# A change to a kernel

A Trainium2 kernel in Tile. Each change is traced through the code before it is run; then its result is given, and at the end why.

## The inputs

From the reference program:

~~~python
D_MODEL = 1024
BATCH = 1
SEQ = 512
DEPTH = 2
DEC_BATCH = 8
DEC_SEQ = 8
PAST_LEN = 2048
PAGE_SIZE = 128
N_EVEN = (DEPTH + 1) // 2
N_ODD = DEPTH // 2
RMS_EPS = 1e-6
D_FF = 4 * D_MODEL
D_A = D_MODEL // 2
DH_A = 64
H_A = D_A // DH_A
BRANCHES = ((128, 1), (512, 4), (2048, 16))
WINDOW = max(w for w, _ in BRANCHES)
ATTN_QBLK = 128
D_B = D_MODEL - D_A
CH_B = 16
G_B = D_B // CH_B
P_B = 64
D_INNER = 2 * D_MODEL
P_C = 64
H_C = D_INNER // P_C
G_C = 4
J_C = H_C // G_C
N_C = 128
CONV_K = 4
CONV_DIM = D_INNER + 2 * G_C * N_C
SSD_CHUNK = 128
kernel_name = 'hybrid_dilated_s5_ssd_decoder_step'
~~~

The reference program's inputs, by name, type and shape:

~~~text
x_prompt: float32 [1, 512, 1024]
x_sample: float32 [8, 8, 1024]
cache_k: float32 [1, 8, 2048, 8, 64]
cache_v: float32 [1, 8, 2048, 8, 64]
state_s5: float32 [1, 8, 32, 64, 2]
state_conv: float32 [1, 8, 3, 3072]
state_ssm: float32 [1, 8, 32, 64, 128]
norm_mix_pre: float32 [2, 1024]
norm_mix_post: float32 [2, 1024]
norm_mlp_pre: float32 [2, 1024]
norm_mlp_post: float32 [2, 1024]
w_mlp_up: float32 [2, 1024, 4096]
w_mlp_down: float32 [2, 4096, 1024]
w_in_even: float32 [1, 1024, 2048]
w_out_even: float32 [1, 1024, 1024]
s5_lambda_re: float32 [1, 32, 64]
s5_lambda_im: float32 [1, 32, 64]
s5_log_dt: float32 [1, 32]
s5_b_re: float32 [1, 32, 64, 16]
s5_b_im: float32 [1, 32, 64, 16]
s5_c_re: float32 [1, 32, 16, 64]
s5_c_im: float32 [1, 32, 16, 64]
s5_d: float32 [1, 32, 16]
s5_w_glu: float32 [1, 512, 512]
s5_b_glu: float32 [1, 512]
w_in_odd: float32 [1, 1024, 5152]
conv_w: float32 [1, 4, 3072]
conv_b: float32 [1, 3072]
dt_bias: float32 [1, 32]
a_log: float32 [1, 32]
d_skip: float32 [1, 32]
gnorm_w: float32 [1, 2048]
w_out_odd: float32 [1, 2048, 1024]
~~~

## The kernel

This version passes the check below. Parts that the changes do not touch are left out, as marked.

~~~python
import math
from contextlib import ExitStack
import numpy as np
import concourse.bass as bass
import concourse.tile as tile
from concourse import mybir
F32 = mybir.dt.float32
F32R = mybir.dt.float32r
ACTF = mybir.ActivationFunctionType
ALU = mybir.AluOpType
AX = mybir.AxisListType
PSUM = bass.MemoryType.PSUM
DRAM = bass.MemoryType.DRAM
D_MODEL, SEQ, DB, DS, PAST = 1024, 512, 8, 8, 2048
TS = DB * DS
T = SEQ + TS
HALF = T // 2
HV = ((0, HALF), (HALF, T))
D_FF = 4096
H_A, DH = 8, 64
G_B, P_B, CH = 32, 64, 16
NCH5 = DB + SEQ // 8
D_INNER, H_C, P_C, G_C, N_C = 2048, 32, 64, 4, 128
CONV_DIM = D_INNER + 2 * G_C * N_C
# ... lines 25 to 27 left out
KEYS = np.array([p for p in range(PAST - 512) if p % 16 < DS] + list(range(PAST - 512, PAST)))
NKT = len(KEYS) // 128
# ... lines 30 to 40 left out
def _constants():
# ... lines 42 to 51 left out
    new = []
    for pair in range(4):
        b2, t2 = np.arange(64)[None, :] // 8, np.arange(64)[None, :] % 8
# ... lines 55 to 77 left out
def host_inputs(x):
# ... lines 79 to 94 left out
    ck, cv = f("cache_k")[0][:, KEYS], f("cache_v")[0][:, KEYS]
# ... lines 96 to 102 left out
    st = f("state_s5")[0].transpose(1, 2, 0, 3)
# ... lines 104 to 110 left out
    col = lambda n: np.pad(np.tile(f(n)[0], 3), (0, 32))[:, None]
# ... lines 112 to 118 left out
OUTS = {
    "yT": (8, 128, T),
    "kT": (4, 128, T),
    "vT": (4, 128, T),
    "s5": (128, 2, 16, 9),
# ... lines 124 to 127 left out
def unpack(r):
    y = r["yT"].reshape(D_MODEL, T).T
    k = r["kT"].reshape(512, T).T
    v = r["vT"].reshape(512, T).T
    c = np.ascontiguousarray
    hd = (H_A, DH)
    s5 = r["s5"].reshape(2, P_B, 2, 16, 9).transpose(4, 3, 0, 1, 2).reshape(9, G_B, P_B, 2)
    cv = r["conv"].reshape(128, 24, 9, 3).transpose(2, 3, 1, 0).reshape(9, 3, CONV_DIM)
    sp = r["ssm_p"].transpose(0, 2, 1).reshape(1, 1, H_C, P_C, N_C)
    ss = r["ssm_s"].transpose(1, 0, 3, 2).reshape(1, DB, H_C, P_C, N_C)
    return (
        c(y[:SEQ].reshape(1, SEQ, D_MODEL)), c(y[SEQ:].reshape(DB, DS, D_MODEL)),
        c(k[:SEQ].reshape((1, 1, SEQ) + hd)), c(v[:SEQ].reshape((1, 1, SEQ) + hd)),
        c(s5[:1][None]), c(cv[:1][None]), c(sp),
# ... lines 142 to 153 stand in the diff
        return f"{s}_{self.n}"
    def mmps(self, name="mm"):
        return self.psp.tile([128, 512], F32, tag="mm", name=self.nm(name), bufs=PS_MM)
# ... lines 157 to 165 stand in the diff
            v = t.rearrange("p (a b c) -> p a b c", a=shape[0], b=shape[1])
        self.nc.sync.dma_start(v, src)
        return v
    def act_tile(self, dt=F32):
        return self.per.tile([128, 8, T], dt, tag="act", name=self.nm("act"), bufs=3)
    def split_tile(self):
        return self.act_tile(F32R), self.act_tile(F32R)
    def act(self, out, in_, func, **kw):
        return self.nc.scalar.activation(out, in_, func, **kw)
    def copy_a(self, out, in_, **kw):
        return self.nc.scalar.activation(out, in_, ACTF.Identity, **kw)
    def project(self, w, order, kchunk, evac, preloaded=None):
# ... lines 178 to 180 left out
        for m, _ in order:
            left[m] = left.get(m, 0) + 1
        for m, hf in order:
            lo, hi = HV[hf]
            if m not in blocks:
                blocks[m] = [self.block(w[m, g], (8, 128)) for g in range(kg)]
            ps = self.mmps("project")
            for g in range(kg):
                for c in range(8):
                    self.nc.tensor.matmul(
                        ps[:, : hi - lo], blocks[m][g][:, c, :], kchunk(g * 8 + c)[:, lo:hi],
                        start=(g == 0 and c == 0), stop=(g == kg - 1 and c == 7),
                    )
            left[m] -= 1
            if not left[m]:
                del blocks[m]
# ... lines 197 to 209 stand in the diff
                if m not in parts:
                    parts[m] = self.split_block(src(m))
                wh, wl = parts[m]
                lo, hi = HV[hf]
                ps = self.mmps("project3")
                out = ps[:, : hi - lo]
                for c in range(8):
                    xh, xl = kchunk(c)
                    self.nc.tensor.matmul(out, wh[:, c, :], xh[:, lo:hi], start=(c == 0), stop=False)
# ... lines 219 to 227 stand in the diff
        w = hi - lo
        ps = self.axps("rstd1")
        n = len(srcs)
# ... lines 231 to 237 stand in the diff
            elif pool and i < n - 1:
                nc.gpsimd.tensor_tensor(acc[:, :w], acc[:, :w], sq[:, :w], ALU.add)
            else:
                if acc is not None:
# ... lines 242 to 248 stand in the diff
    def nw(self, kind, layer, c):
        i = (kind * 2 + layer) * 8 + c
        return self.normw[:, i:i + 1]
    def scaled(self, out, in_, wcol, r):
        self.nc.vector.scalar_tensor_tensor(out, in_, wcol, r, op0=ALU.mult, op1=ALU.mult)
    def post_then_pre(self, m, h, hf, post, pre):
        nc, x = self.nc, self.x
        sl = slice(*HV[hf])
        r = self.rstd([m[:, c, sl] for c in range(8)], D_MODEL, hf)
        for c in range(8):
            self.scaled(m[:, c, sl], m[:, c, sl], self.nw(*post, c), r)
            eng = nc.gpsimd if c % 3 == 1 else nc.vector
            eng.tensor_tensor(x[:, c, sl], x[:, c, sl], m[:, c, sl], ALU.add)
        if pre is None:
            return
        r = self.rstd([x[:, c, sl] for c in range(8)], D_MODEL, hf)
        if isinstance(h, tuple):
            self.norm_split(x, h, hf, pre, r)
        else:
            for c in range(8):
                self.scaled(h[:, c, sl], x[:, c, sl], self.nw(*pre, c), r)
# ... lines 270 to 276 stand in the diff
        nc, per, a = self.nc, self.per, self.a
        self.ident = per.tile([128, 128], F32, name="ident")
        self.normw = per.tile([128, 64], F32, name="normw")
        self.ones = per.tile([128, 128], F32, name="ones")
        self.eps = per.tile([128, 1], F32, name="eps")
        nc.vector.memset(self.ones, 1.0)
        nc.vector.memset(self.eps, EPS)
        nc.sync.dma_start(self.ident, a["ident"])
    def even(self):
        nc, tc, a, per = self.nc, self.tc, self.a, self.per
        nE = 1280 + 256 + 17 + 64 + 16
        x0 = self.act_tile()
        with ExitStack() as es:
            ev = es.enter_context(tc.tile_pool(name="ev", bufs=1))
            self.ev = ev
            for hf in range(2):
                for c in range(8):
                    nc.sync.dma_start(x0[:, c, slice(*HV[hf])], a["xT"][c][:, slice(*HV[hf])])
# ... lines 295 to 298 left out
            self.ce = ev.tile([128, nE], F32, name="ce")
            nc.sync.dma_start(self.ce, a["ce"])
            h = self.split_tile()
            for hf in range(2):
                sl = slice(*HV[hf])
                r = self.rstd([x0[:, c, sl] for c in range(8)], D_MODEL, hf, pool=False)
                self.norm_split(x0, h, hf, (0, 0), r)
            self.s5_small()
            qk = self.act_tile()
            vt = ev.tile([128, 4, 512], F32, name="vt")
            vs = ev.tile([64, 512], F32, name="vs")
            ud = self.drp.tile([8, 512, NCH5], F32, name="ud")
            tmp = {}
            def evac(m, hf, ps):
                lo, hi = HV[hf]
                if m < 4:
                    self.copy_a(qk[:, m, lo:hi], ps, scale=DH ** -0.5)
                elif m < 8:
                    nc.vector.tensor_copy(qk[:, m, lo:hi], ps)
                    if hf:
# ... lines 319 to 331 stand in the diff
                                ps[:, :8 * n].rearrange("p (j t) -> p j t", t=8))
                    if hf:
                        self.copy_a(u[:, :, 0:8].rearrange("p t j -> p j t"),
                                    ps[:, SEQ - lo:].rearrange("p (j t) -> p j t", t=8))
# ... lines 336 to 372 stand in the diff
        for e in range(2):
            strips.append(ev.tile([128, 512], F32, tag="strip", name=self.nm("strip"), bufs=2))
            nc.sync.dma_start(strips[e], a["strips"][2 * c + e])
        for qb in range(4):
            nk = (qb + 1) * 128
# ... lines 378 to 384 stand in the diff
                nc.vector.tensor_tensor_reduce(out=p[:, :nk], in0=ps[:, :nk], in1=strips[e][:, 512 - nk:], scale=-1.0,
# ... lines 386 to 393 stand in the diff
                pts.append(pt)
                if e:
                    nc.vector.tensor_copy(pt[:, :nk], pt_ps[:, :nk])
                else:
                    self.copy_a(pt[:, :nk], pt_ps[:, :nk])
            for kb in range(qb + 1):
                for e in range(2):
# ... lines 401 to 420 stand in the diff
                                         tile_position=(0, 32 * c))
                width += 256
            if i == nbank - 1:
                for b2 in range(2):
                    for c in range(4):
# ... lines 426 to 452 stand in the diff
            if full < n:
                eng(pt[:TS, full * 128:n * 128], ps[:TS, full * 128:n * 128])
# ... lines 455 to 464 stand in the diff
                        nc.tensor.matmul(ops[32 * c:32 * c + 32, b2 * 128:b2 * 128 + 128],
# ... lines 466 to 487 stand in the diff
        v.tensor_scalar(k, k, MAGIC, None, ALU.subtract)
        v.scalar_tensor_tensor(t, k, -TWO_PI_HI, t, op0=ALU.mult, op1=ALU.add)
        v.scalar_tensor_tensor(t, k, -TWO_PI_LO, t, op0=ALU.mult, op1=ALU.add)
        v.tensor_scalar(t, t, PI_LO, -PI_LO, ALU.min, ALU.max)
    def s5_small(self):
        nc, ev = self.nc, self.ev
# ... lines 494 to 501 left out
        kvec, self.mvec, i16 = self.ce[:, o:o + 17], self.ce[:, o + 17:o + 81], self.ce[0:16, o + 81:o + 97]
# ... lines 503 to 507 left out
        ang = ev.tile([128, 2, 16, 17], F32, tag="q4", name="ang", bufs=NQ4)
        angk = ev.tile([128, 2, 16, 17], F32, tag="q4", name="angk", bufs=NQ4)
        kb = kvec.unsqueeze(1).to_broadcast([128, 16, 17])
        mag = ev.tile([128, 16, 17], F32, tag="q4", name="mag", bufs=NQ4)
        tt(mag, ar.unsqueeze(2).to_broadcast([128, 16, 17]), kb, ALU.mult)
        tt(ang[:, 0], th.unsqueeze(2).to_broadcast([128, 16, 17]), kb, ALU.mult)
# ... lines 514 to 525 left out
        nr, den, fr, fi, t1 = (sm(n, [16]) for n in ("nr", "den", "fr", "fi", "t1"))
# ... lines 527 to 540 left out
        b_in = ev.tile([128, 2, 16, 16], F32, tag="q4", name="b_in", bufs=NQ4)
        nc.sync.dma_start(b_in.rearrange("p r g c -> p (r g c)"), self.a["pe"][:, 852:])
        bb = sm("bb", [2, 16, 16])
        t2 = ev.tile([128, 16, 16], F32, tag="q4", name="t2", bufs=NQ4)
# ... lines 545 to 559 left out
    def s5_mats(self, qd):
        nc, ev = self.nc, self.ev
        g0 = qd * 4
        gs = slice(g0, g0 + 4)
        tt, pt = nc.vector.tensor_tensor, nc.gpsimd.tensor_tensor
        cl = ev.tile([128, 2, 4, 9, 16], F32, tag="cl", name=self.nm("cl"), bufs=1)
# ... lines 566 to 568 left out
        t1 = t2 = ev.tile([128, 4, 9, 16], F32, tag="q4", name=self.nm("tmp"), bufs=NQ4)
        f = lambda t: t.rearrange("p a b c -> p (a b c)")
        tt(cl[:, 0], cr, lr, ALU.mult)
        pt(t1, ci, li, ALU.mult)
        tt(cl[:, 0], cl[:, 0], t1, ALU.subtract)
        tt(cl[:, 1], cr, li, ALU.mult)
        pt(t2, ci, lr, ALU.mult)
        nc.vector.scalar_tensor_tensor(f(cl[:, 1]), f(cl[:, 1]), -1.0, f(t2), op0=ALU.mult, op1=ALU.subtract)
        bp = ev.tile([128, 2, 4, 8, 16], F32, tag="q4", name=self.nm("bp"), bufs=NQ4)
        tmp = ev.tile([128, 2, 512], F32, tag="q4", name=self.nm("tmp"), bufs=NQ4)
        t1, t2 = (tmp[:, i].rearrange("p (a b c) -> p a b c", a=4, b=8) for i in range(2))
        sh = [128, 4, 8, 16]
        br, bi = (self.bb[:, i, gs, :].unsqueeze(2).to_broadcast(sh) for i in range(2))
        lr, li = (x[:, gs, 9:17].unsqueeze(3).to_broadcast(sh) for x in (self.LR, self.LI))
        tt(bp[:, 0], br, lr, ALU.mult)
        pt(t1, bi, li, ALU.mult)
        tt(bp[:, 0], bp[:, 0], t1, ALU.subtract)
# ... lines 586 to 597 stand in the diff
            rows = slice(e * 64, e * 64 + 64)
            for gp in range(4):
                for ri in range(2):
                    nc.tensor.matmul(ps[0:16, gp * 128:gp * 128 + 128], self.bb[rows, ri, g0 + gp, :],
                                     cl[rows, ri, gp, 0:8, :].rearrange("p a b -> p (a b)"), start=(ri == 0), stop=(ri == 1))
            self.copy_a(hs.rearrange("p (a e) b -> p e a b", e=2)[:, e], ps[0:16].rearrange("p (a b) -> p a b", a=4))
        di = ev.tile([16, 8, 16], F32, tag="di", name=self.nm("di"), bufs=1)
        tt(di, self.s5d[:, 8 * qd:8 * qd + 8].unsqueeze(2).to_broadcast([16, 8, 16]), self.i16.unsqueeze(1).to_broadcast([16, 8, 16]), ALU.mult)
        tt(hs[:, :, 0:16], hs[:, :, 0:16], di, ALU.add)
# ... lines 607 to 612 stand in the diff
        tt(rot[:, 0], self.mvec.unsqueeze(1).to_broadcast(sh), self.thr[:, gs].unsqueeze(2).to_broadcast(sh), ALU.mult)
        nc.gpsimd.tensor_scalar(rot[:, 1], rot[:, 0], math.pi / 2, 0.0, ALU.add, ALU.add)
        fr = rot.rearrange("p a b c -> p (a b c)")
        self.reduce_angle(fr, rk)
        self.act(fr, fr, ACTF.Sin)
        r8 = ev.tile([128, 4, 64], F32, tag="r8", name=self.nm("r8"), bufs=1)
        nc.gpsimd.tensor_copy(r8, self.R8[:, gs].unsqueeze(2).to_broadcast(sh))
        nc.gpsimd.memset(r8[:, :, 0:1], 0.0)
        return cl, bct, tm, rot, r8
    def s5_load(self, ud):
        u = self.ev.tile([128, 32, NCH5], F32, name="u")
        gl = self.ev.tile([128, 4, 8, NCH5], F32, name="gl")
        for tau in range(8):
            self.nc.sync.dma_start(u[tau * 16:tau * 16 + 16], ud[tau].rearrange("(g c) j -> c g j", c=16))
        return u, gl
    def s5(self, u, gl_):
# ... lines 629 to 635 stand in the diff
            for ri in range(2):
                ps = self.axps("s51")
                for gp in range(4):
                    for e in range(2):
                        rows = slice(e * 64, e * 64 + 64)
                        nc.tensor.matmul(ps[rows, gp * 72:gp * 72 + 72], bct[:, ri, gp * 128 + e * 64:gp * 128 + e * 64 + 64],
                                         u[:, 8 * qd + 2 * gp + e, :], start=True, stop=True)
                self.copy_a(x[:, ri].rearrange("p a b -> p (a b)"), ps[:, :288])
            w = ev.tile([128, 4, 4, 64], F32, tag="q4", name=self.nm("w"), bufs=NQ4)
            sn, cs = rot[:, 0], rot[:, 1]
            xr, xi = x[:, 0, :, 8:], x[:, 1, :, 8:]
            tt(w[:, 0], xr, cs, ALU.mult)
            pt(w[:, 2], xi, sn, ALU.mult)
            tt(w[:, 0], w[:, 0], w[:, 2], ALU.add)
            tt(w[:, 1], xi, cs, ALU.mult)
            pt(w[:, 3], xr, sn, ALU.mult)
# ... lines 652 to 654 left out
            for ri in range(2):
                nc.vector.tensor_tensor_scan(f3(z[:, ri]), f3(r8), f3(w[:, ri]), 0.0, ALU.mult, ALU.add)
            ss = ev.tile([128, 2, 4, NCH5 + 1], F32, tag="s5s", name=self.nm("s5s"), bufs=1)
            zr, zi = z[:, 0], z[:, 1]
            tt(ss[:, 0, :, 9:], zr, cs, ALU.mult)
            pt(w[:, 2], zi, sn, ALU.mult)
            tt(ss[:, 0, :, 9:], ss[:, 0, :, 9:], w[:, 2], ALU.subtract)
            tt(ss[:, 1, :, 9:], zr, sn, ALU.mult)
            pt(w[:, 3], zi, cs, ALU.mult)
# ... lines 664 to 668 left out
            nc.gpsimd.tensor_copy(so[:, :, gs, 0:1], ss[:, :, :, NCH5:])
            l8r, l8i = (t[:, gs, 8:9].to_broadcast([128, 4, 8]) for t in (self.LR, self.LI))
            q = ev.tile([128, 4, 4, 8], F32, tag="s5q", name=self.nm("s5q"), bufs=1)
            pt(q[:, 0], self.h0r[:, gs, :], l8r, ALU.mult)
            pt(q[:, 1], self.h0i[:, gs, :], l8i, ALU.mult)
            pt(q[:, 2], self.h0r[:, gs, :], l8i, ALU.mult)
            pt(q[:, 3], self.h0i[:, gs, :], l8r, ALU.mult)
            pt(q[:, 0], q[:, 0], q[:, 1], ALU.subtract)
# ... lines 677 to 682 stand in the diff
                rows = slice(e * 64, e * 64 + 64)
                for gp in range(4):
                    gl = 2 * gp + e
                    out = ps[:NCH5, gp * 128:gp * 128 + 128]
                    nc.tensor.matmul(out, u[:, 8 * qd + gl, :], tm[:, gl, :], start=True, stop=False)
                    for ri in range(2):
                        nc.tensor.matmul(out, ss[rows, ri, gp, 0:NCH5], cl[rows, ri, gp, 1:9, :].rearrange("p a b -> p (a b)"),
                                         start=False, stop=(ri == 1))
# ... lines 691 to 701 stand in the diff
        gf = gl.rearrange("p f t j -> p f (t j)")
        for mp in range(2):
            wb = self.block(a["w_glu"][mp].rearrange("p m k n -> p (m k) n"), (8, 128))
            for m2 in range(2):
                m = 2 * mp + m2
                for th in range(2):
                    ps = self.mmps("s5_glu")
                    for c in range(4):
                        nc.tensor.matmul(ps[:, :288], wb[:, m2 * 4 + c, :], gf[:, c, th * 288:th * 288 + 288], start=(c == 0), stop=(c == 3))
                    sg = ev.tile([128, 4, NCH5], F32, tag="sg", name=self.nm("sg"), bufs=2)
                    self.act(sg.rearrange("p a b -> p (a b)"), ps[:, :288], ACTF.Tanh, scale=0.5, bias=self.bglu[:, m:m + 1])
                    nc.gpsimd.tensor_scalar(sg, sg, 0.5, 0.5, ALU.mult, ALU.add)
                    ts = slice(4 * th, 4 * th + 4)
                    nc.vector.tensor_tensor(sg, sg, gl[:, m, ts], ALU.mult)
                    for part in range(2):
                        tok = slice(0, SEQ) if part == 0 else slice(SEQ, T)
                        src = sg[:, :, 8:] if part == 0 else sg[:, :, 0:8]
                        oh, ol = (t[:, 4 + m, tok].rearrange("p (j t) -> p t j", t=8)[:, ts] for t in o)
                        self.split_into(oh, ol, src)
    def out_proj_even(self, o):
        m = self.act_tile()
        w = self.a["w_out_e"]
        def evac(i, hf, ps):
            self.copy_a(m[:, i, slice(*HV[hf])], ps)
        self.project3(lambda i: w[i, 0], [[(i, 0), (i, 1)] for i in range(6)] + [[(6, 0), (7, 0), (6, 1), (7, 1)]],
                      lambda c: (o[0][:, c, :], o[1][:, c, :]), evac)
        return m
    def mlp(self, layer, h, mx):
# ... lines 730 to 733 left out
        for seg in range(4):
            a2 = {}
            def up(i, hf, ps):
                sl = slice(*HV[hf])
# ... lines 738 to 743 left out
            first = 8 * seg
# ... lines 745 to 751 left out
            def down(i, hf, ps):
                sl = slice(*HV[hf])
# ... lines 754 to 762 left out
    def odd(self, h, late):
        nc, tc, a, per = self.nc, self.tc, self.a, self.per
        tt, pt, v = nc.vector.tensor_tensor, nc.gpsimd.tensor_tensor, nc.vector
        stt = nc.vector.scalar_tensor_tensor
        with ExitStack() as es:
            od = es.enter_context(tc.tile_pool(name="od", bufs=1))
# ... lines 769 to 771 left out
            d0 = od.tile([96, T], F32, tag="cv", name="d0", bufs=NCV)
# ... lines 773 to 783 left out
            dtr = od.tile([96, T], F32, tag="cv", name="dtr", bufs=NCV)
            xs, bc, raws = {}, {}, {}
            def conv_tile(m, raw, out):
                acc = od.tile([128, 600], F32, tag="cv", name=self.nm("cacc"), bufs=NCV)
# ... lines 788 to 790 left out
                th = od.tile([128, 600], F32, tag="cv", name=self.nm("cth"), bufs=NCV)
# ... lines 792 to 795 left out
            def raw_evac(m, hf, ps):
                lo, hi = HV[hf]
                if hf == 0:
                    raw = raws[m] = od.tile([128, 603], F32, tag="cv", name=self.nm("raw"), bufs=NCV)
# ... lines 800 to 811 left out
            def evac(mt, hf, ps):
                sl = slice(*HV[hf])
                if mt < 16:
                    th = od.tile([128, HALF], F32, tag="cv", name=self.nm("zth"), bufs=NCV)
# ... lines 816 to 827 left out
                else:
                    key = ("B" if m < 20 else "C", (m - 16) % 4)
                    bc[key] = od.tile([128, T], F32, tag=key[0], name=self.nm(key[0]), bufs=1 if key[0] == "B" else 2)
# ... lines 831 to 833 left out
            def proj(mts, lead=False):
                order = [(m, hf) for m in mts for hf in range(2)]
                if lead:
                    order = [(m, hf) for hf in range(2) for m in mts]
                self.project(w, order, hc, evac)
            def dt_proj():
# ... lines 840 to 842 left out
                for hf in range(2):
                    sl = slice(*HV[hf])
# ... lines 845 to 849 left out
                big = lambda n: od.tile([96, T], F32, tag="cv", name=self.nm(n), bufs=NCV)
# ... lines 851 to 885 left out
                tot = od.tile([32, 32, 12], F32, tag="cv", name="tot", bufs=NCV)
# ... lines 887 to 911 left out
            for part in range(2):
                def evac_o(i, hf, ps, part=part):
                    sl = slice(*HV[hf])
# ... lines 915 to 918 left out
                if part == 0:
                    order = [(i, hf) for i in range(8) for hf in range(2)]
                else:
                    order = [(i, hf) for i in range(6) for hf in range(2)] + [(6, 0), (7, 0), (6, 1), (7, 1)]
                self.project(wo[:, part:part + 1], order, lambda c, part=part: gn[part][:, c, :], evac_o)
        return m
    def ssd_group(self, g, bt, ct, xg, acs, tok, et, mask_p, mask_s, blk, dsk, gnw, gnc):
        nc, a, od = self.nc, self.a, self.od
        tt, pt, v = nc.vector.tensor_tensor, nc.gpsimd.tensor_tensor, nc.vector
# ... lines 928 to 931 left out
        ps = self.axps("ssd_group1")
        for c in range(4):
            sl = slice(c * 128, c * 128 + 128)
            nc.tensor.matmul(ps[:, sl], bt[:, sl], ct[:, sl], start=True, stop=True)
        tt(cb, ps.rearrange("p (c l) -> p c l", c=4), mask_p.unsqueeze(1).to_broadcast([128, 4, 128]), ALU.mult)
        ps = self.axps("ssd_group2")
        nc.tensor.matmul(ps[:64, :64], bt[:, SEQ:], ct[:, SEQ:], start=True, stop=True)
        tt(cbs, ps[:64, :64], mask_s, ALU.mult)
        ps = self.axps("ssd_group3")
# ... lines 941 to 944 left out
        ps = self.axps("ssd_group4")
# ... lines 946 to 949 left out
        st = od.tile([128, 3, 512], F32, tag="st", name=self.nm("st"), bufs=1)
        fin = od.tile([128, 512], F32, tag="t2", name=self.nm("fin"), bufs=NT2)
        xws = od.tile([64, 512], F32, tag="xws", name=self.nm("xws"), bufs=1)
        for c in range(5):
# ... lines 954 to 964 left out
            ps = self.axps("ssd_group6")
            nc.tensor.matmul(ps, btk[:, c, :], xw, start=True, stop=True)
            if c == 0:
                self.copy_a(st[:, 0, :], ps)
            else:
                dec = et[:, hs, c:c + 1].to_broadcast([128, 8, 64])
                sc = st[:, c, :] if c < 3 else fin
                pt(sc.rearrange("p (h d) -> p h d", h=8), st[:, c - 1, :].rearrange("p (h d) -> p h d", h=8), dec, ALU.mult)
                tt(sc, sc, ps, ALU.add)
        nc.sync.dma_start(a["ssm_p"][g], fin)
        aps = self.axps("ssd_group7")
        for j in range(8):
            nc.tensor.matmul(aps[:, j * 64:j * 64 + 64], self.ident[0:32, 8 * g + j:8 * g + j + 1].to_broadcast([32, 128]),
                             acs[0:32, SEQ:], start=True, stop=True)
# ... lines 979 to 981 left out
        msf = ms.rearrange("p a b -> p (a b)")
        v.tensor_scalar(msf, msf, 0.0, None, ALU.min)
        self.act(msf, msf, ACTF.Exp)
        tt(ms, ms, cbs.unsqueeze(1).to_broadcast([64, 8, 64]), ALU.mult)
# ... lines 986 to 992 stand in the diff
                             start=(j < 2), stop=False, skip_group_check=True)
        for b2 in range(DB // 2):
            hb = self.block(a["h0"][g][b2], (2, 512))
            for i in range(2):
                b = 2 * b2 + i
                for j in range(8):
                    rows = slice((j % 2) * 64, (j % 2) * 64 + 64)
                    col = (j // 2) * 64 + b * 8
                    nc.tensor.matmul(ys[rows, col:col + 8], hb[:, i, j * 64:j * 64 + 64], ces[:, j, b * 8:b * 8 + 8],
                                     start=False, stop=(b == DB - 1 and j >= 6), skip_group_check=True)
                ps = self.axps("ssd_group9")
# ... lines 1004 to 1006 left out
                pt(hn.rearrange("p (h d) -> p h d", h=8), hb[:, i, :].rearrange("p (h d) -> p h d", h=8), dec, ALU.mult)
                tt(hn, hn, ps, ALU.add)
                nc.sync.dma_start(a["ssm_s"][g, b], hn)
        for i in range(4):
            ft = 4 * g + i
            yp = self.accps("ssd_group10")
            for e in range(2):
                hd = 8 * g + 2 * i + e
                rows = slice(e * 64, e * 64 + 64)
                cols = slice((2 * i + e) * 64, (2 * i + e) * 64 + 64)
                ap_ = self.axps("ssd_group11")
                nc.tensor.matmul(ap_, self.ident[0:32, hd:hd + 1].to_broadcast([32, 128]), acs[0:32, 0:SEQ], start=True, stop=True)
# ... lines 1019 to 1024 left out
                ce = od.tile([128, 512], F32, tag="t2", name=self.nm("ce_"), bufs=NT2)
                self.act(ce, ap_, ACTF.Exp)
                pt(ce[:, 128:], ce[:, 128:], ct[:, 128:SEQ], ALU.mult)
                for c in range(4):
                    out = yp[rows, c * 128:c * 128 + 128]
                    nc.tensor.matmul(out, xd[:, c, cols], mt[:, c, :], start=True, stop=(c == 0))
                    if c:
                        nc.tensor.matmul(out, st[:, c - 1, cols], ce[:, c * 128:c * 128 + 128], start=False, stop=True)
            y = xg[:, i, :]
            stt(y[:, :SEQ], y[:, :SEQ], dsk[:, ft:ft + 1], yp, op0=ALU.mult, op1=ALU.add)
            stt(y[:, SEQ:], y[:, SEQ:], dsk[:, ft:ft + 1], ys[:, i * 64:i * 64 + 64], op0=ALU.mult, op1=ALU.add)
            gt = gnc(ft)
            stt(gt, y, 0.5, gt, op0=ALU.mult, op1=ALU.mult)
        for hf in range(2):
            sl = slice(*HV[hf])
            r = self.rstd([gnc(4 * g + i)[:, sl] for i in range(4)], D_INNER // G_C, hf)
            for i in range(4):
                t = gnc(4 * g + i)[:, sl]
                self.scaled(t, t, gnw[:, 4 * g + i:4 * g + i + 1], r)
    def run(self):
        nc, tc, a = self.nc, self.tc, self.a
# ... lines 1046 to 1051 stand in the diff
        m = self.out_proj_even(o)
        h = self.split_tile()
        for hf in range(2):
            self.post_then_pre(m, h, hf, (1, 0), (2, 0))
        with tc.tile_pool(name="mx0", bufs=1) as mx:
# ... lines 1057 to 1060 left out
        m = self.odd(h, late)
        h = self.split_tile()
        for hf in range(2):
            self.post_then_pre(m, h, hf, (1, 1), (2, 1))
        with tc.tile_pool(name="mx1", bufs=1) as mx:
            m = self.mlp(1, h, mx)
            for hf in range(2):
                sl = slice(*HV[hf])
# ... lines 1069 to 1087 stand in the diff
def kernel(**inputs):
    import concourse.bacc as bacc
    from concourse.bass_utils import run_bass_kernel_spmd
    arrays = host_inputs(inputs)
    nc = bacc.Bacc("TRN2", target_bir_lowering=False, num_devices=1)
# ... lines 1093 to 1099 left out
~~~

## The check

Each version is built for the chip and then run in the instruction-level simulator with its race detector on. The run must end, and the outputs must be finite and agree with the reference within bounds. A version can fail by a data race, a semaphore race, a deadlock, NaN or inf, wrong values, a read of memory that it has not written, or a refusal by the build. The simulator fills memory that was never written with NaN and refuses most reads of bytes that still belong to an earlier tile. Tile gives a tile its slot at its first write; tiles of one tag take their slots in the order in which the code first writes them, while other ready work may be reordered; a deadlock over slots is found when the kernel is built.

## Change 1, to the kernel above

~~~diff
--- before.py
+++ after.py
@@ -142,12 +142,19 @@
         c(k[SEQ:].reshape((1, DB, DS) + hd)), c(v[SEQ:].reshape((1, DB, DS) + hd)),
         c(s5[1:][None]), c(cv[1:][None]), c(ss),
     )
+def merge(streams, order):
+    for name in order:
+        next(streams[name], None)
+    for g in streams.values():
+        for _ in g:
+            pass
 class _Kernel:
     def __init__(self, tc, a, ctx):
         self.tc, self.nc, self.a, self.ctx = tc, tc.nc, a, ctx
         self.per = ctx.enter_context(tc.tile_pool(name="per", bufs=1))
         self.psp = ctx.enter_context(tc.tile_pool(name="psp", bufs=1, space=PSUM))
         self.drp = ctx.enter_context(tc.tile_pool(name="drp", bufs=1, space=DRAM))
+        self.late = None
         self.n = 0
     def nm(self, s):
         self.n += 1
@@ -157,9 +164,16 @@
     def axps(self, name="ax"):
         return self.psp.tile([128, 512], F32, tag="ax", name=self.nm(name), bufs=PS_AX)
     def accps(self, name="acc"):
-        return self.psp.tile([128, 512], F32, tag="acc", name=self.nm(name), bufs=8 - PS_MM - PS_AX)
+        return self.psp.tile([128, 512], F32, tag="acc", name=self.nm(name), bufs=1)
+    def dacps(self, name="dac"):
+        return self.psp.tile([128, 512], F32, tag="dac", name=self.nm(name), bufs=1)
+    def pick(self, ways, i):
+        return {"m": self.mmps, "x": self.axps, "t": self.trps, "a": self.accps}[ways[i % len(ways)]]
+    def trps(self, name="tr"):
+        return self.psp.tile([128, 512], F32, tag="tr", name=self.nm(name), bufs=PS_TR)
     def block(self, src, shape, ring=None):
-        t = self.per.tile([128, 1024], F32, tag="w" if ring is None else ring, name=self.nm("w"), bufs=NW if ring is None else NS)
+        pool, tag, bufs = ring or (self.per, "w", NW)
+        t = pool.tile([128, 1024], F32, tag=tag, name=self.nm("w"), bufs=bufs)
         if len(shape) == 2:
             v = t.rearrange("p (a b) -> p a b", a=shape[0])
         else:
@@ -197,13 +211,17 @@
             evac(m, hf, ps[:, : hi - lo])
     def split_block(self, src):
         raw = self.block(src, (8, 128))
-        hi = self.per.tile([128, 8, 128], F32R, tag="wh", name=self.nm("wh"), bufs=NS)
-        lo = self.per.tile([128, 8, 128], F32R, tag="wl", name=self.nm("wl"), bufs=NS)
+        pool, bufs = (self.late, NS) if self.late else (self.ev, NSE)
+        hi = pool.tile([128, 8, 128], F32R, tag="wh", name=self.nm("wh"), bufs=bufs)
+        lo = pool.tile([128, 8, 128], F32R, tag="wl", name=self.nm("wl"), bufs=bufs)
         f = lambda t: t.rearrange("p a b -> p (a b)")
         self.copy_a(f(hi), f(raw))
         self.nc.vector.tensor_tensor(f(lo), f(raw), f(hi).bitcast(F32), ALU.subtract)
         return hi, lo
-    def project3(self, src, rounds, kchunk, evac):
+    def project3(self, *args):
+        for _ in self.project3_steps(*args):
+            pass
+    def project3_steps(self, src, rounds, kchunk, evac):
         for steps in rounds:
             parts = {}
             for m, hf in steps:
@@ -219,9 +237,14 @@
                     self.nc.tensor.matmul(out, wh[:, c, :], xl[:, lo:hi], start=False, stop=False)
                     self.nc.tensor.matmul(out, wl[:, c, :], xh[:, lo:hi], start=False, stop=(c == 7))
                 evac(m, hf, out)
+                yield
     def split_into(self, hi, lo, t):
         self.copy_a(hi, t)
         self.nc.vector.tensor_tensor(lo, t, hi.bitcast(F32), ALU.subtract)
+    def scratch(self, tag, bufs):
+        if self.late is None:
+            return self.ev.tile([128, HALF], F32, tag="ap", name=self.nm(tag), bufs=NAP)
+        return self.late.tile([128, HALF], F32, tag=tag, name=self.nm(tag), bufs=bufs)
     def rstd(self, srcs, n_feat, hf, pool=True):
         nc, per = self.nc, self.per
         lo, hi = HV[hf]
@@ -231,7 +254,7 @@
         acc = None
         for i, s in enumerate(srcs):
             first = pool and i == 0 and n > 2
-            sq = per.tile([128, HALF], F32, tag="nacc" if first else "nsq", name=self.nm("sq"), bufs=2)
+            sq = self.scratch("nacc" if first else "nsq", 2)
             self.act(sq[:, :w], s, ACTF.Square)
             if first:
                 acc = sq
@@ -242,7 +265,7 @@
                     nc.tensor.matmul(ps[:, :w], self.ones, acc[:, :w], start=True, stop=False)
                 nc.tensor.matmul(ps[:, :w], self.ones, sq[:, :w], start=(i == 0), stop=(i == n - 1))
                 acc = None
-        r = per.tile([128, HALF], F32, tag="nr", name=self.nm("r"), bufs=2)
+        r = self.scratch("nr", 2)
         self.act(r[:, :w], ps[:, :w], ACTF.Ln, bias=self.eps, scale=1.0 / n_feat)
         self.act(r[:, :w], r[:, :w], ACTF.Exp, scale=-0.5)
         return r[:, :w]
@@ -270,7 +293,7 @@
     def norm_split(self, x, h, hf, pre, r):
         sl = slice(*HV[hf])
         for c in range(8):
-            t = self.per.tile([128, HALF], F32, tag="nht", name=self.nm("nht"), bufs=2)
+            t = self.scratch("nht", 2)
             self.scaled(t, x[:, c, sl], self.nw(*pre, c), r)
             self.split_into(h[0][:, c, sl], h[1][:, c, sl], t)
     def start(self):
@@ -319,13 +342,13 @@
                         nc.sync.dma_start(a["kT"][m - 4], qk[:, m, :])
                 elif m < 12:
                     if hf == 0:
-                        tmp[m] = ev.tile([128, T], F32, tag="q4", name=self.nm("vf"), bufs=NQ4)
+                        tmp[m] = ev.tile([128, T], F32, tag="vf", name=self.nm("vf"), bufs=1)
                     self.copy_a(tmp[m][:, lo:hi], ps)
                     if hf:
                         v_tokens(m - 8, tmp.pop(m))
                 else:
                     if hf == 0:
-                        tmp[m] = ev.tile([128, 8, NCH5], F32, tag="q4", name=self.nm("us"), bufs=NQ4)
+                        tmp[m] = ev.tile([128, 8, NCH5], F32, tag="vf", name=self.nm("us"), bufs=1)
                     u = tmp[m]
                     n = (min(hi, SEQ) - lo) // 8
                     self.copy_a(u[:, :, 8 + lo // 8:8 + lo // 8 + n].rearrange("p t j -> p j t"),
@@ -336,37 +359,47 @@
                         nc.sync.dma_start(ud[:, (m - 12) * 128:(m - 11) * 128, :].rearrange("t p j -> p t j"), u)
             def v_tokens(i, vf):
                 nc.sync.dma_start(a["vT"][i], vf)
-                ps = self.axps("v_tokens")
+                ps = self.trps("v_tokens")
                 for t in range(4):
                     nc.tensor.transpose(ps[:, t * 128:t * 128 + 128], vf[:, t * 128:t * 128 + 128], self.ident)
                 self.copy_a(vt[:, :, i * 128:i * 128 + 128], ps.rearrange("p (a b) -> p a b", a=4))
-                ps = self.axps("v_tokens")
+                ps = self.trps("v_tokens")
                 nc.tensor.transpose(ps[:64, :128], vf[:, SEQ:], self.ident)
                 nc.vector.tensor_copy(vs[:, i * 128:i * 128 + 128], ps[:64, :128])
             w = a["w_in_e"]
-            proj = lambda rounds: self.project3(lambda m: w[m, 0], rounds, lambda c: (h[0][:, c, :], h[1][:, c, :]), evac)
             one = lambda ms: [[(m, 0), (m, 1)] for m in ms]
-            proj([[(12, 0), (13, 0), (12, 1), (13, 1)]] + one([14, 15]))
-            u, gl = self.s5_load(ud)
-            self.s5(u, gl)
-            proj(one([0, 1, 2, 3]))
+            proj = lambda rounds: self.project3_steps(lambda m: w[m, 0], rounds, lambda c: (h[0][:, c, :], h[1][:, c, :]), evac)
+            rounds = [[(12, 0), (13, 0), (12, 1), (13, 1)]] + one([14, 15, 0, 1, 2, 3, 4, 5, 6, 7, 8, 9, 10, 11])
+            ug = []
+            def s5():
+                u, gl = self.s5_load(ud)
+                ug.append(gl)
+                yield from self.s5(u, gl)
             qbd = ev.tile([128, 4, 4, 2, 32], F32, name="qbd")
             nc.gpsimd.memset(qbd, 0.0)
-            for b2 in range(2):
-                for e in range(2):
-                    rows = slice(e * 64, e * 64 + 64)
-                    col = 16 * b2 + 8 * e
-                    for c in range(4):
-                        nc.gpsimd.tensor_copy(qbd[rows, c, :, b2, col:col + 8],
-                                              qk[rows, c, SEQ:].rearrange("p (i b t) -> p b i t", b=2, t=8)[:, b2])
-            proj(one([4, 8, 5, 9, 6, 10, 7, 11]))
+            def sample():
+                for b2 in range(2):
+                    for e in range(2):
+                        rows = slice(e * 64, e * 64 + 64)
+                        col = 16 * b2 + 8 * e
+                        for c in range(4):
+                            nc.gpsimd.tensor_copy(qbd[rows, c, :, b2, col:col + 8],
+                                                  qk[rows, c, SEQ:].rearrange("p (i b t) -> p b i t", b=2, t=8)[:, b2])
+                for i in range(4):
+                    yield from self.attn_sample(i, qk, qbd, vs)
+            def prompt():
+                for c in range(4):
+                    yield from self.attn_prompt(c, qk, vt)
+            merge({"p": proj(rounds), "s": s5(), "d": sample(), "a": prompt()}, MERGE)
+            gl = ug[0]
             o = self.split_tile()
-            for i in range(4):
-                self.attn_prompt(i, qk, vt, o)
-                self.attn_sample(i, qk, qbd, vs, o)
             self.s5_glu(gl, o)
+            for hf in range(2):
+                for c in range(4):
+                    sl = slice(*HV[hf])
+                    self.split_into(o[0][:, c, sl], o[1][:, c, sl], qk[:, c, sl])
         return o
-    def attn_prompt(self, c, qk, vt, o):
+    def attn_prompt(self, c, qk, vt):
         nc, ev, a = self.nc, self.ev, self.a
         ops = self.accps("attn_prompt1")
         strips = []
@@ -378,7 +411,7 @@
             pts = []
             for e in range(2):
                 rows = slice(e * 64, e * 64 + 64)
-                ps = self.axps("attn_prompt2")
+                ps = self.pick(PS_S, 2 * qb + e)("attn_prompt2")
                 nc.tensor.matmul(ps[:, :nk], qk[rows, c, qb * 128:qb * 128 + 128], qk[rows, 4 + c, 0:nk], start=True, stop=True)
                 p = ev.tile([128, 512], F32, tag="ap", name=self.nm("ap"), bufs=NAP)
                 st = ev.tile([128, 3], F32, tag="ast", name=self.nm("ast"), bufs=4)
@@ -386,8 +419,8 @@
                                                scalar=3e38, op0=ALU.add, op1=ALU.min, accum_out=st[:, 0:1])
                 self.act(p[:, :nk], p[:, :nk], ACTF.Exp, scale=-1.0, bias=st[:, 0:1], accum_out=st[:, 1:2])
                 nc.vector.reciprocal(st[:, 2:3], st[:, 1:2])
-                nc.gpsimd.tensor_scalar(p[:, :nk], p[:, :nk], st[:, 2:3], 0.0, ALU.mult, ALU.add)
-                pt_ps = self.axps("attn_prompt3")
+                nc.vector.tensor_scalar(p[:, :nk], p[:, :nk], st[:, 2:3], None, ALU.mult)
+                pt_ps = self.pick(PS_T, 2 * qb + e)("attn_prompt3")
                 for kb in range(qb + 1):
                     nc.tensor.transpose(pt_ps[:, kb * 128:kb * 128 + 128], p[:, kb * 128:kb * 128 + 128], self.ident)
                 pt = ev.tile([128, 512], F32, tag="apt", name=self.nm("apt"), bufs=NPT)
@@ -401,20 +434,25 @@
                     hd = 2 * c + e
                     nc.tensor.matmul(ops[e * 64:e * 64 + 64, qb * 128:qb * 128 + 128], vt[:, kb, hd * 64:hd * 64 + 64],
                                      pts[e][:, kb * 128:kb * 128 + 128], start=(kb == 0), stop=(kb == qb))
-        self.split_into(o[0][:, c, 0:SEQ], o[1][:, c, 0:SEQ], ops)
-    def attn_sample(self, pair, qk, qbd, vs, o):
+            yield
+        self.copy_a(qk[:, c, 0:SEQ], ops)
+    def attn_sample(self, pair, qk, qbd, vs):
         nc, ev, a = self.nc, self.ev, self.a
         nk = NKT * 128
         nbank = (NKB + 1) // 2
         st = ev.tile([128, 10], F32, tag="dst", name=self.nm("dst"), bufs=2)
         ss, widths = [], []
-        rings = [None, "wh", "wl"]
+        nb = [0]
+        def ring():
+            nb[0] += 1
+            ways = RINGS[pair]
+            return {"k": (ev, "kv", NKV), "w": None, "h": (ev, "wh", NSE), "l": (ev, "wl", NSE)}[ways[nb[0] % len(ways)]]
         for i in range(nbank):
-            ps = self.axps("attn_sample1")
+            ps = self.pick(PS_DS[pair], i)("attn_sample1")
             width = 0
             for j in range(2 * i, min(2 * i + 2, NKB)):
                 for b2 in range(2):
-                    kb = self.block(a["ck"][2 * pair + b2, j], (4, 256))
+                    kb = self.block(a["ck"][2 * pair + b2, j], (4, 256), ring())
                     for c in range(4):
                         nc.tensor.matmul(ps[32 * c:32 * c + 32, (j % 2) * 256:(j % 2) * 256 + 256],
                                          qbd[:, c, pair, b2, :], kb[:, c, :], start=(b2 == 0), stop=(b2 == 1),
@@ -426,27 +464,29 @@
                         nc.tensor.matmul(ps[32 * c:32 * c + 32, 256:256 + TS], qbd[:, c, pair, b2, :],
                                          qk[:, 4 + c, SEQ:], start=(b2 == 0), stop=(b2 == 1), tile_position=(0, 32 * c))
             lo = i * 512
-            s = ev.tile([128, 512], F32, tag="ap", name=self.nm("ds"), bufs=NAP)
+            s = ev.tile([128, 512], F32, tag="ds", name=self.nm("ds"), bufs=NDS)
             nc.vector.tensor_tensor_reduce(out=s[:, :width], in0=ps[:, :width], in1=self.ce[:, lo:lo + width],
                                            scale=-1.0, scalar=3e38, op0=ALU.add, op1=ALU.min, accum_out=st[:, i:i + 1])
             if i == nbank - 1:
-                nb = self.ce[:, nk + pair * 64:nk + pair * 64 + 64]
-                nc.vector.tensor_tensor_reduce(out=s[:, 256:256 + TS], in0=ps[:, 256:256 + TS], in1=nb, scale=-1.0,
+                new = self.ce[:, nk + pair * 64:nk + pair * 64 + 64]
+                nc.vector.tensor_tensor_reduce(out=s[:, 256:256 + TS], in0=ps[:, 256:256 + TS], in1=new, scale=-1.0,
                                                scalar=3e38, op0=ALU.add, op1=ALU.min, accum_out=st[:, 3:4])
                 width += TS
             ss.append(s)
             widths.append(width)
+            if i < nbank - 1:
+                yield
         nc.vector.tensor_reduce(st[:, 4:5], st[:, 0:4], axis=AX.X, op=ALU.min)
         pts = []
         for i in range(nbank):
             s, width = ss[i], widths[i]
             self.act(s[:, :width], s[:, :width], ACTF.Exp, scale=-1.0, bias=st[:, 4:5], accum_out=st[:, 5 + i:6 + i])
-            ps = self.axps("attn_sample2")
+            ps = self.trps("attn_sample2")
             n = (width + 127) // 128
             for j in range(n):
                 kw = min(128, width - j * 128)
                 nc.tensor.transpose(ps[:kw, j * 128:j * 128 + 128], s[:, j * 128:j * 128 + kw], self.ident)
-            pt = ev.tile([128, 512], F32, tag="apt", name=self.nm("dpt"), bufs=NPT)
+            pt = ev.tile([128, 512], F32, tag="dpt", name=self.nm("dpt"), bufs=NDP)
             full = width // 128
             eng = nc.vector.tensor_copy if i == 1 else self.copy_a
             eng(pt[:, :full * 128], ps[:, :full * 128])
@@ -455,10 +495,11 @@
             pts.append(pt)
         nc.vector.tensor_reduce(st[:, 8:9], st[:, 5:8], axis=AX.X, op=ALU.add)
         nc.vector.reciprocal(st[:, 9:10], st[:, 8:9])
-        ops = self.accps("attn_sample3")
+        yield
+        ops = self.dacps("attn_sample3")
         for j in range(NKB):
             for b2 in range(2):
-                vb = self.block(a["cv"][2 * pair + b2, j], (2, 512))
+                vb = self.block(a["cv"][2 * pair + b2, j], (2, 512), ring())
                 for i in range(2):
                     kt = 2 * j + i
                     for c in range(4):
@@ -466,22 +507,24 @@
                                          pts[kt // 4][:, kt % 4 * 128 + 32 * c:kt % 4 * 128 + 32 * c + 32],
                                          vb[:, i, c * 128:c * 128 + 128], start=(kt == 0), stop=False,
                                          tile_position=(0, 32 * c), skip_group_check=True)
+            yield
         for b2 in range(2):
             for c in range(4):
                 nc.tensor.matmul(ops[32 * c:32 * c + 32, b2 * 128:b2 * 128 + 128],
                                  pts[NKT // 4][:TS, NKT % 4 * 128 + 32 * c:NKT % 4 * 128 + 32 * c + 32],
                                  vs[:, c * 128:c * 128 + 128], start=False, stop=True,
                                  tile_position=(0, 32 * c), skip_group_check=True)
-        on = ev.tile([128, 256], F32, tag="ap", name=self.nm("don"), bufs=NAP)
+        on = ev.tile([128, 256], F32, tag="ds", name=self.nm("don"), bufs=NDS)
         nc.vector.tensor_scalar(on, ops[:, :256], st[:, 9:10], None, ALU.mult)
-        tp = self.axps("attn_sample4")
+        tp = self.trps("attn_sample4")
         for b2 in range(2):
             nc.tensor.transpose(tp[:, b2 * 128:b2 * 128 + 128], on[:, b2 * 128:b2 * 128 + 128], self.ident)
             for e in range(2):
                 rows = slice(e * 64, e * 64 + 64)
                 col = SEQ + 16 * pair + 8 * b2
                 src = tp[rows, b2 * 128:b2 * 128 + 128].rearrange("p (c x t) -> p c x t", c=4, x=4)[:, :, 2 * b2 + e, :]
-                self.split_into(o[0][rows, 0:4, col:col + 8], o[1][rows, 0:4, col:col + 8], src)
+                nc.vector.tensor_copy(qk[rows, 0:4, col:col + 8], src)
+        yield
     def reduce_angle(self, t, k):
         v = self.nc.vector
         v.tensor_scalar(k, t, 1.0 / (2.0 * math.pi), MAGIC, ALU.mult, ALU.add)
@@ -586,12 +629,14 @@
         tt(bp[:, 1], br, li, ALU.mult)
         pt(t2, bi, lr, ALU.mult)
         tt(bp[:, 1], bp[:, 1], t2, ALU.add)
+        yield
         bct = ev.tile([128, 2, 512], F32, tag="bct", name=self.nm("bct"), bufs=1)
         for ri in range(2):
             ps = self.axps("s5_mats1")
             for j in range(4):
                 nc.tensor.transpose(ps[:, j * 128:j * 128 + 128], bp[:, ri, j].rearrange("p a b -> p (a b)"), self.ident)
             self.copy_a(bct[:, ri], ps)
+        yield
         hs = ev.tile([16, 8, 128], F32, tag="q4", name=self.nm("hs"), bufs=NQ4)
         for e in range(2):
             ps = self.axps("s5_mats2")
@@ -607,6 +652,7 @@
         tm = self.tmats[qd % NTM]
         for tau in range(8):
             nc.sync.dma_start(tm[tau * 16:tau * 16 + 16, :, tau * 16:], hs[:, :, 0:128 - tau * 16])
+        yield
         rot = ev.tile([128, 2, 4, 64], F32, tag="rot", name=self.nm("rot"), bufs=1)
         rk = ev.tile([128, 512], F32, tag="q4", name=self.nm("rk"), bufs=NQ4)
         sh = [128, 4, 64]
@@ -629,7 +675,8 @@
         nc, ev, a = self.nc, self.ev, self.a
         tt, pt = nc.vector.tensor_tensor, nc.gpsimd.tensor_tensor
         for qd in range(4):
-            cl, bct, tm, rot, r8 = self.s5_mats(qd)
+            cl, bct, tm, rot, r8 = yield from self.s5_mats(qd)
+            yield
             g0 = qd * 4
             gs = slice(g0, g0 + 4)
             x = ev.tile([128, 2, 4, NCH5], F32, tag="s5x", name=self.nm("s5x"), bufs=1)
@@ -677,6 +724,7 @@
             pt(q[:, 2], q[:, 2], q[:, 3], ALU.add)
             pt(so[:, 0, gs, 1:], q[:, 0], x[:, 0, :, 0:8], ALU.add)
             pt(so[:, 1, gs, 1:], q[:, 2], x[:, 1, :, 0:8], ALU.add)
+            yield
             ysb = ev.tile([NCH5, 8, 128], F32, tag="q4", name=self.nm("ysb"), bufs=NQ4)
             for e in range(2):
                 ps = self.axps("s52")
@@ -691,11 +739,13 @@
                 dst = ysb.rearrange("p t (g e c) -> p e g t c", g=4, e=2)[:, e]
                 src = ps[:NCH5].rearrange("p (g t c) -> p g t c", g=4, t=8)
                 self.copy_a(dst, src)
+            yield
             for th in range(2):
                 ps = self.axps("s53")
                 for t in range(4):
                     nc.tensor.transpose(ps[:, t * 72:t * 72 + 72], ysb[:, 4 * th + t, :], self.ident[:NCH5, :NCH5])
                 self.act(gl_[:, qd, 4 * th:4 * th + 4, :].rearrange("p a b -> p (a b)"), ps[:, :288], ACTF.Gelu_apprx_tanh)
+            yield
         nc.sync.dma_start(a["s5"], self.s5o)
     def s5_glu(self, gl, o):
         nc, ev, a = self.nc, self.ev, self.a
@@ -986,7 +1036,7 @@
         ces = od.tile([128, 8, 64], F32, tag="ces", name=self.nm("ces"), bufs=1)
         self.act(ces.rearrange("p a b -> p (a b)"), aps, ACTF.Exp)
         pt(ces, ces, ct[:, SEQ:].unsqueeze(1).to_broadcast([128, 8, 64]), ALU.mult)
-        ys = self.accps("ssd_group8")
+        ys = self.dacps("ssd_group8")
         for j in range(8):
             rows = slice((j % 2) * 64, (j % 2) * 64 + 64)
             nc.tensor.matmul(ys[rows, (j // 2) * 64:(j // 2) * 64 + 64], xd[:64, 4, j * 64:j * 64 + 64], ms[:, j, :],
@@ -1046,6 +1096,7 @@
         self.start()
         o = self.even()
         late = self.ctx.enter_context(tc.tile_pool(name="late", bufs=1))
+        self.late = late
         self.x = late.tile([128, 8, T], F32, name="x")
         for c in range(8):
             nc.sync.dma_start(self.x[:, c, :], a["xT"][c])
@@ -1069,19 +1120,40 @@
                 self.post_then_pre(m, None, hf, (3, 1), None)
                 for c in range(8):
                     nc.sync.dma_start(a["yT"][c][:, sl], self.x[:, c, sl])
-NW = 4
-NS = 3
+NW = 2
+NS = 4
+NSE = 2
 NQ4 = 3
-NAP = 4
+NAP = 3
+NDS = 3
+NDP = 3
 NTM = 1
-NPT = 4
+RINGS = ("k", "k", "kkkwwhhll", "kkkwwhhll")
+NKV = 3
+NPT = 3
 PS_MM = 3
-PS_AX = 3
+PS_AX = 2
+PS_TR = 1
+PS_DS = ("x", "x", "x", "x")
+PS_S = "m"
+PS_T = "t"
 NA2 = 9
 TAIL = 4
 NCV = 6
 NT2 = 6
 LEAD = 6
+def _schedule():
+    t = [("p", 2.95 * i) for i in range(24)]
+    for c in range(4):
+        t += [("p", A_T0 + A_DT * c), ("p", A_T0 + A_DT * c + 0.1)]
+        t += [("a", A_T0 + A_DT * (c + i / 4) + 0.2) for i in range(4)]
+    t += [("s", S_T0 + S_DT * i) for i in range(29)]
+    t += [("d", D_T0 + D_DT * i) for i in range(37)]
+    return "".join(n for n, _ in sorted(t, key=lambda z: z[1]))
+S_T0, S_DT = 24.0, 4.0
+D_T0, D_DT = 72.0, 3.3
+A_T0, A_DT = 80.0, 20.0
+MERGE = _schedule()
 def build(tc, aps):
     with ExitStack() as ctx:
         _Kernel(tc, aps, ctx).run()
~~~

### Trace

1. The diff, hunk by hunk.
- `merge` steps four generators in `MERGE` order, then drains them.
- PSUM: tags `mm` 3, `ax` 2, `tr` 1, `acc` 1, `dac` 1. `block` takes a (pool, tag, bufs) ring.
- `split_block` draws `wh`/`wl` from `ev` (2) or `late` (4). `project3_steps` yields after each evac.
- `scratch` uses `ap` in `ev` while `late` is None.
- `vf` and `us` share a new tag `vf`, bufs=1. `v_tokens` uses `tr`.
- `even` merges projection "p", S5 "s", sample attention "d" and prompt attention "a". Attention results go back into `qk` and are split after `s5_glu`.
- `attn_prompt` scales `p` on Vector. `attn_sample` gets tags `ds`, `dpt`, `dac`, rings and yields.
- `s5`/`s5_mats` get yields. `ys` moves to `dac`. `run` sets `self.late`. New constants and `_schedule`.

2. PSUM space: 3 + 2 + 1 + 1 + 1 = 8 tiles of [128, 512] fp32, each 2 KiB, one bank. The Trainium skill's PSUM page gives 8 banks of 2 KiB per partition. It fits exactly.

3. Is tag `vf` with one slot a deadlock in the round `[(12, 0), (13, 0), (12, 1), (13, 1)]`? Step 1 writes tmp[12], taking the slot. Step 2 first writes tmp[13], which must wait for tmp[12]'s release. That release needs step 3's evac and the DMA to `ud`. Step 3 needs a `mm` bank: step 1's is free again, step 2's is held, and there are three. Its weights are already in `parts[12]`, since NSE=2 holds 12 and 13 together. So step 3's matmuls and copies can become ready and be placed ahead of step 2's copy, and the first writes keep the order 12, then 13. This is a tight spot, but no cycle forms as long as ready work may move.

4. Steps of "p": the first round gives 4 yields. Then 14 and 15 bring the count to 8, m=0..3 to 16, m=4..7 to 24, and m=8 is steps 25 and 26, m=9 27 and 28, m=10 29 and 30, m=11 31 and 32. `_schedule` has 24 tokens at 2.95·i, the last at 67.85, plus two at 80, 100, 120 and 140 (with +0.1). The total is 32, in agreement.

5. Does "s" load `ud` too early? Its first token is at 24.0. "p" tokens i=0..8 come at or before 23.6, making nine steps, and `ud` is complete after step 8 (m=15, hf=1). The read in `s5_load` is traced after its writes. Closed by `S_T0 = 24.0`.

6. Does "d" read queries and keys too early? Its first token is at 72.0, after 67.85, when steps 1 to 24 have filled `qk[:, 0:8]`. The `qbd` copies and the last-bank read of `qk[:, 4 + c, SEQ:]` therefore follow their writers.

7. Does "a" read too early? `attn_prompt(c)` reads `vt[:, kb, hd * 64:...]` with hd = 2c+e, hence columns 128c to 128c+127. `v_tokens(c)` writes exactly those at 80.1 + 20c, and "a" starts chunk c at 80.2 + 20c. Closed for c=0, and for c=3 at 140.2 against 140.1. The overwrite `self.copy_a(qk[:, c, 0:SEQ], ops)` comes after all four qb blocks of that c have read chunk c.

8. The remaining cross-stream operand is `vs`. Who writes it? Only `nc.vector.tensor_copy(vs[:, i * 128:i * 128 + 128], ps[:64, :128])` in `v_tokens(i)`, run in the hf=1 evac of m=8+i. The writes stand at 80.1 (columns 0:128), 100.1 (128:256), 120.1 (256:384) and 140.1 (384:512). No memset of `vs` stands in the printed lines; its tile is simply created.

9. When does pair 0 read `vs`? KEYS has 768 + 512 = 1280 entries, so NKT=10. The last bank holds one 256-wide block before the new keys at column 256, so NKB=5 and nbank=3, matching `st[:, 5:8]`. Calls to "d":
- #1 bank 0; #2 bank 1; #3 bank 2, softmax, yield before `dacps`.
- #4 to #8: value blocks j=0..4.
- #9: the matmuls on `vs[:, c * 128:c * 128 + 128]` for c=0..3, then the final yield.

Nine per pair, 36 for four, plus one to finish, equals the 37 tokens of `range(37)`. The count confirms itself.

10. Token #9 is i=8, at 72 + 3.3·8 = 98.4. By then "p" has made 24 + 2 = 26 steps, so only m=8 is finished and only `vs[:, 0:128]` is written. The matmuls for c=1, 2, 3 read `vs[:, 128:512]`, whose writers are traced later, at 100.1, 120.1 and 140.1. Tile derives dependencies from traced order, so these reads precede the writes, which merely wait for the readers. The slot exists because the first write was at 80.1, but 384 of its columns were never written.

11. A middle and a last pair. Pair 1's read is token i=17 at 128.1, where columns 384:512 are still unwritten. Pair 2's is i=26 at 157.8, after 140.1, and is sound; pair 3's, at i=35 and 187.5, likewise. The fault sits in pairs 0 and 1.

12. Remaining places. `ds` has 3 slots: three score tiles, then `on`, whose slot frees once the transposes have read a score tile. `dpt` has 3 for three tiles per pair. Ring "h"/"l" blocks are consumed at once by their matmuls. `ap` with 3 holds `r`, `nht` and `sq`. `nc.vector.tensor_scalar(p..., st[:, 2:3], None, ALU.mult)` has SBUF operands, legal for Vector. `ys` on `dac` is alone on that tag in `ssd_group`. The SBUF total cannot be formed, because tiles are left out.

13. Weighing: the tight `vf` slot of step 3 is possible trouble only if ready work could not move. The `vs` read of step 10 is fixed by the schedule string and holds on every schedule. The forecast is a refused or NaN-filled read of never-written SBUF in pair 0's new-token value matmul at c=1. Any NaN in the sample outputs would be its consequence.

Verdict before the run: it reads memory that it has not written, or goes out of bounds (chance of passing: 4 in 100).

### Result

The version read memory that it had not written, or went out of bounds.

~~~text
RuntimeError: Attempt to read data for sbuf tensor vs_285 (id: 73) accessed memory that's uninitialized
~~~

## Trying a fix

Step 10 found this fault: `vs_285` is the `vs` tile, 384 of whose columns are unwritten at pair 0's ninth "d" call, at 98.4. Step 11 adds pair 1. Moving `D_T0` past 113.7 puts pair 0's read after the last write, at 140.1; later pairs follow.

~~~diff
--- before.py
+++ after.py
@@ -1152,5 +1152,5 @@
     return "".join(n for n, _ in sorted(t, key=lambda z: z[1]))
 S_T0, S_DT = 24.0, 4.0
-D_T0, D_DT = 72.0, 3.3
+D_T0, D_DT = 116.0, 3.3
 A_T0, A_DT = 80.0, 20.0
 MERGE = _schedule()
~~~

Pair 0's ninth call now stands at 116 + 26.4 = 142.4, after `v_tokens(3)` at 140.1, and pair 1's at 172.1. All token counts stay at 32, 29, 37 and 16, and no tile or pool size changes. Pairs 2 and 3 take `w`, `wh` and `wl` slots only after "p" has ended. The risk is a slot deadlock in the new interleaving, or wrong values that the stopped run hid; both seem unlikely. Chance of passing: 86 in 100.

The patched version passed the check.

The run confirms the cause; the patched version was not run on a chip. The patch cures the fault: both early reads of `vs` now follow its last write. It gives up part of the interleaving, and so orders more than the fault needs. The last of the other streams' tokens is at 155.2, and 25 of 37 "d" tokens now come later, against 11 before. Only the ninth calls of pairs 0 and 1 needed the delay; by step 11 those of pairs 2 and 3 already came after 140.1. No other printed place needs mending.

## Why change 1 failed

The rule is the check's own: most reads of memory not yet written fail, this matmul's read of `vs` included. Tile takes its dependencies from the traced order, so a writer traced after a reader waits for it and cannot save the read. Before the change, `proj(one([4, 8, 5, 9, 6, 10, 7, 11]))` was traced whole before `attn_sample`.

A chip would be harmed too (not run): the matmul would multiply leftover SBUF bytes into the sample outputs of the two early pairs.

The trace in hindsight. The forecast was right, and by the right cause. Steps 8 to 10 decided it, and they hold. Step 9 inferred NKB=5 because its definition is left out; the 37 tokens and `st[:, 5:8]` support it. Step 12 left the SBUF total open, and this build reached the simulator, so space was not the obstacle. The single `vf` slot doubted in step 3 also stands in the patched version, which builds and runs, so it is no deadlock there.

To carry over. When straight-line phases become generators merged by a timed order, count the yields up to each read of a shared tile and compare its token time with the writer of every column slice, since a first write to one slice leaves the others unwritten.
